# A change to a kernel

A Trainium2 kernel in raw Bass. Each change is traced through the code before it is run; then its result is given, and at the end why.

## The inputs

From the reference program:

~~~python
D_MODEL = 1024
BATCH = 1
SEQ = 512
DEPTH = 1
GDN_HEADS = 4
GDN_HEAD_DIM = 128
GDN_WIDTH = GDN_HEADS * GDN_HEAD_DIM
CONV_WIDTH = 4
GDN_CHUNK = 64
DSA_HEADS = 4
DSA_HEAD_DIM = 128
DSA_WIDTH = DSA_HEADS * DSA_HEAD_DIM
Q_RANK = 256
KV_RANK = 256
IDX_HEADS = 16
IDX_DIM = 64
IDX_TOPK_MAX = 256
Q_BLOCK = 128
REL_BUCKETS = 32
REL_MAX_DIST = 1024
PEER_HEADS = 8
PEER_KEYS = 128
PEER_EXPERTS = PEER_KEYS * PEER_KEYS
PEER_KEY_DIM = 256
PEER_TOPK = 16
PEER_BLOCK = 128
MIX_WIDTH = GDN_WIDTH + DSA_WIDTH
IN_SPLIT_SIZES = (GDN_WIDTH, GDN_WIDTH, GDN_WIDTH, GDN_WIDTH, GDN_HEADS, GDN_HEADS,
                  Q_RANK, KV_RANK, IDX_DIM, IDX_HEADS)
IN_WIDTH = sum(IN_SPLIT_SIZES)
EPS = 1e-6
F32 = jnp.float32
kernel_name = "hybrid_gdn_dsa_peer_block"
_drawn_inputs = setup_inputs
def setup_inputs(seed: int = 0) -> dict:
    key = jax.random.key(seed)
    ks = jax.random.split(key, 24)
    nrm = lambda k, shape, s: jax.random.normal(k, shape, F32) * s
    gain = lambda k, shape: 1.0 + 0.02 * jax.random.normal(k, shape, F32)
    dt = jnp.exp(jax.random.uniform(ks[4], (DEPTH, GDN_HEADS), F32, math.log(1e-3), math.log(1e-1)))
    return {
        "x": nrm(ks[0], (BATCH, SEQ, D_MODEL), 1.0),
        "ln1_g": gain(ks[1], (DEPTH, D_MODEL)),
        "w_in": nrm(ks[2], (DEPTH, D_MODEL, IN_WIDTH), D_MODEL ** -0.5),
        "conv_w": nrm(ks[3], (DEPTH, CONV_WIDTH, 3 * GDN_WIDTH), CONV_WIDTH ** -0.5),
        "a_log": jnp.log(jax.random.uniform(ks[5], (DEPTH, GDN_HEADS), F32, 1.0, 16.0)),
        "dt_bias": dt + jnp.log(-jnp.expm1(-dt)),
        "gdn_norm_g": gain(ks[6], (DEPTH, GDN_HEAD_DIM)),
        "q_norm_g": gain(ks[7], (DEPTH, Q_RANK)),
        "kv_norm_g": gain(ks[8], (DEPTH, KV_RANK)),
        "w_q_up": nrm(ks[9], (DEPTH, Q_RANK, DSA_WIDTH), Q_RANK ** -0.5),
        "w_qidx_up": nrm(ks[10], (DEPTH, Q_RANK, IDX_HEADS * IDX_DIM), Q_RANK ** -0.5),
        "w_kv_up": nrm(ks[11], (DEPTH, KV_RANK, 2 * DSA_WIDTH), KV_RANK ** -0.5),
        "idx_ln_g": gain(ks[12], (DEPTH, IDX_DIM)),
        "idx_ln_b": nrm(ks[13], (DEPTH, IDX_DIM), 0.02),
        "w_out": nrm(ks[14], (DEPTH, MIX_WIDTH, D_MODEL), MIX_WIDTH ** -0.5),
        "ln2_g": gain(ks[15], (DEPTH, D_MODEL)),
        "peer_w_query": nrm(ks[16], (DEPTH, D_MODEL, PEER_HEADS * PEER_KEY_DIM), D_MODEL ** -0.5),
        "peer_sub_keys_1": nrm(ks[17], (DEPTH, PEER_HEADS, PEER_KEYS, PEER_KEY_DIM // 2), (PEER_KEY_DIM // 2) ** -0.5),
        "peer_sub_keys_2": nrm(ks[18], (DEPTH, PEER_HEADS, PEER_KEYS, PEER_KEY_DIM // 2), (PEER_KEY_DIM // 2) ** -0.5),
        "peer_u": nrm(ks[19], (DEPTH, PEER_EXPERTS, D_MODEL), D_MODEL ** -0.5),
        "peer_v": nrm(ks[20], (DEPTH, PEER_EXPERTS, D_MODEL), PEER_HEADS ** -0.5),
        "rel_bias": nrm(ks[21], (REL_BUCKETS, DSA_HEADS), 0.5),
        "final_g": gain(ks[22], (D_MODEL,)),
    }
def setup_inputs(seed=0):
    import zlib
    import numpy as np
    out = dict(_drawn_inputs(seed))
    spreads = {}
    factors = {'gdn_norm_g': 21.178,
     'q_norm_g': 3.041,
     'kv_norm_g': 5.239,
     'idx_ln_g': 3.426,
     'idx_ln_b': 3.719,
     'final_g': 7.969,
     'ln2_g': 7.972}
    for name, (base, spread) in spreads.items():
        noise = np.random.default_rng([zlib.crc32(name.encode()), seed]).standard_normal(out[name].shape)
        drawn = base * np.exp(spread * noise) if base else spread * noise
        out[name] = __import__('jax').numpy.asarray(drawn.astype(out[name].dtype))
    for name, factor in factors.items():
        out[name] = (out[name] * factor).astype(out[name].dtype)
    return out
~~~

## The kernel

This version passes the check below. Parts that the changes do not touch are left out, as marked.

~~~python
from contextlib import ExitStack
import math
import numpy as np
import concourse.bass as bass
from concourse import mybir
F32 = mybir.dt.float32
F32R = mybir.dt.float32r
U32 = mybir.dt.uint32
ACT = mybir.ActivationFunctionType
ALU = mybir.AluOpType
AX = mybir.AxisListType
P = 128
T = 512
NB = T // P
D = 1024
DC = D // P
H = 4
# ... lines 18 to 21 left out
IH, IDIM = 16, 64
# ... lines 23 to 27 left out
PAD = CONV - 1
# ... lines 29 to 31 left out
NEG = -1e30
TAKEN = -3.0e38
OUT_OF_REACH = -2.0e38
C_ID, C_ONES, C_CUM, C_STRICT, C_SAME, C_HALF0, C_ANTI, C_IOTA, C_M0, C_MT = 0, 1, 2, 3, 4, 5, 7, 8, 9, 10
# ... lines 36 to 39 left out
def constants():
# ... lines 41 to 68 left out
class Tables:
    def __init__(self, nc, outer):
        self.nc = nc
        self.held = []
        self.bank = [outer.enter_context(nc.psum_tensor(f"bank{i}", [P, T], F32)) for i in range(8)]
        self.cst = outer.enter_context(nc.sbuf_tensor("cst", [P, C_N * P], F32))
        self.vec = outer.enter_context(nc.sbuf_tensor("vec", [P, V_N], F32))
# ... lines 76 to 82 left out
    def c(self, k, n=1):
        return self.cst[:, k * P:(k + n) * P]
    def per_block(self, k):
        return self.cst[:, k * P:(k + 1) * P].unsqueeze(1).to_broadcast([P, NB, P])
def blocks(ap):
    return ap.rearrange("p (b c) -> p b c", b=NB)
def pairs(eng, cuts, body):
    for k, (a, b) in enumerate(zip(cuts, cuts[1:])):
        if b - a == 1:
            body(a, k)
# ... lines 93 to 99 stand in the diff
        t.sem(f"{tag}_{k}") for k in ("w_high", "w_low", "summed", "stored", "high", "low"))
    side = side(stored) if side else {}
    if fetch:
        arrived, tables_in = [t.sem(f"{tag}_arrived{c}") for c in range(DC // 2)], t.sem(f"{tag}_tables_in")
        norm_cols = slice(0, (C_ONES + 1) * P)
    plain = ((0, 1, n // 2), lambda u, s, k: None)
    if gain is not None:
        squared, added, rooted, inverted, normed = (
            t.sem(f"{tag}_{k}") for k in ("squared", "added", "rooted", "inverted", "normed"))
    with ExitStack() as ctx:
        raw = ctx.enter_context(nc.sbuf_tensor(f"{tag}_raw", [P, 2, D], F32))
# ... lines 111 to 117 stand in the diff
        with nc.Block() as block:
            @block.sync
            def _(sp):
                def load(u, k):
                    for s in range(2):
                        if k:
                            sp.wait_ge(w_low, 2 * u + s - 1)
                        sp.dma_start(raw[:, s, :], w_d[2 * u + s]).then_inc(loaded[s], 16)
                if fetch:
                    x_d, cst_d, vec_d = fetch
                    sp.dma_start(t.cst[:, norm_cols], cst_d[:, norm_cols]).then_inc(tables_in, 16)
                    for c in range(DC // 2):
                        sp.dma_start(source[:, 2 * c:2 * c + 2, :], x_d[:, 2 * c:2 * c + 2, :]).then_inc(arrived[c], 16)
                    sp.dma_start(t.vec[:], vec_d).then_inc(tables_in, 16)
                pairs(sp, (0, 1, n // 2), load)
                if fetch:
                    rest = slice(norm_cols.stop, C_N * P)
                    sp.dma_start(t.cst[:, rest], cst_d[:, rest]).then_inc(tables_in, 16)
                    sp.wait_ge(tables_in, 48)
            @block.scalar
            def _(act):
                a = nc.scalar.activation
                cuts, other = side.get("scalar", plain)
                def w_split(u, s, first):
# ... lines 142 to 144 left out
                    a(whi[:, s, :], raw[:, s, :], ACT.Copy).then_inc(w_high, 1)
                def store(u, s):
                    if add is None:
                        act.wait_ge(summed, 2 * u + s + 1)
                        a(dest(2 * u + s), t.bank[s][:], ACT.Copy).then_inc(stored, 1)
                def pair(u, k):
# ... lines 151 to 155 left out
                    if k == 0:
                        if gain is not None:
# ... lines 158 to 160 left out
                            a(root[:, 0, :], t.bank[7][:], ACT.Ln, scale=1.0 / D,
                              bias=t.vec[:, V_EPS:V_EPS + 1]).then_inc(rooted, 1)
                            act.wait_ge(rooted, 1)
                            a(root[:, 1, :], root[:, 0, :], ACT.Exp, scale=-0.5).then_inc(inverted, 1)
                        for c in range(DC):
                            if gain is not None:
                                act.wait_ge(normed, c + 1)
                            a(hi[:, c, :], y[:, c, :], ACT.Copy).then_inc(high, 1)
                if gain is not None:
                    for c in range(DC):
                        if fetch and c % 2 == 0:
                            act.wait_ge(arrived[c // 2], 16)
                        a(y[:, c, :], source[:, c, :], ACT.Square).then_inc(squared, 1)
# ... lines 174 to 177 left out
            def _(dve):
# ... lines 179 to 184 left out
                def store(u, s):
                    if add is not None:
                        dve.wait_ge(summed, 2 * u + s + 1)
                        nc.vector.tensor_tensor(dest(2 * u + s), add(2 * u + s), t.bank[s][:],
                                                ALU.add).then_inc(stored, 1)
# ... lines 190 to 209 left out
            def _(pe):
# ... lines 211 to 234 left out
def convolution(t, proj, conv, sq, root):
# ... lines 236 to 240 left out
    def side(stored):
        def vector(u, s, k):
            if k in (1, 2):
                j = 2 * (u - 1) + s
                for tap in range(CONV):
                    weight = v[:, bass.ds(V_CONV + j * CONV + tap, 1)]
                    if tap == 0:
                        nc.vector.wait_ge(stored, j + 1)
                        nc.vector.tensor_scalar(conv[:, j, :], proj[:, j, 0:T], weight, None,
                                                ALU.mult).then_inc(taps, 1)
                    else:
                        nc.vector.wait_ge(taps, CONV * j + tap)
                        nc.vector.scalar_tensor_tensor(conv[:, j, :], proj[:, j, tap:tap + T], weight, conv[:, j, :],
                                                       ALU.mult, ALU.add).then_inc(taps, 1)
            elif k == 3:
# ... lines 256 to 259 left out
                nc.vector.scalar_tensor_tensor(conv[:, j, :], conv[:, j, :], v[:, bass.ds(V_QK + j, 1)],
                                               root[:, s, :], ALU.mult, ALU.mult).then_inc(normed, 1)
        def scalar(u, s, k):
            if k in (2, 3, 4):
                j = 2 * (u - 2) + s
                nc.scalar.wait_ge(taps, CONV * (j + 1))
                nc.scalar.activation(conv[:, j, :], conv[:, j, :], ACT.Silu).then_inc(silu, 1)
                if k == 2:
                    nc.scalar.wait_ge(silu, j + 1)
                    nc.scalar.activation(sq[:, j, :], conv[:, j, :], ACT.Square).then_inc(squared, 1)
            if k in (4, 5):
                j = 2 * (u - 1) + s
                nc.scalar.wait_ge(stored, j + 1)
                z = proj[:, j, PAD:PAD + T]
                nc.scalar.activation(z, z, ACT.Silu).then_inc(silu, 1)
            if k in (4, 5, 6):
# ... lines 276 to 279 left out
                nc.scalar.activation(root[:, s, :], t.bank[2 + s][:], ACT.Sqrt,
                                     bias=v[:, V_EPS:V_EPS + 1]).then_inc(rooted, 1)
# ... lines 282 to 284 left out
                nc.tensor.wait_ge(squared, j + 1)
                if k == 3:
                    nc.tensor.wait_ge(rooted, j - 1)
                nc.tensor.matmul(t.bank[2 + s][:], t.c(C_ONES), sq[:, j, :], start=True,
                                 stop=True).then_inc(sumsq, 1)
        return {"vector": ((0, 1, NQKV, NQKV + 1, NPAIR), vector),
# ... lines 291 to 304 stand in the diff
            return ctx.enter_context(nc.sbuf_tensor("gdn_" + name, shape, F32))
        keyed = sb("keyed", [P, 2 * H, T])
        sq = sb("sq", [P, 2 * H, T])
        ab = sb("ab", [P, NB, 8])
        small = sb("small", [P, 16, 16])
        ghalf = sb("ghalf", [P, 2, 16])
# ... lines 311 to 316 left out
        qk = conv[:, 0:2 * H]
        kbg, kdec, vb = keyed[:, 0:H], keyed[:, H:2 * H], conv[:, 2 * H:3 * H]
# ... lines 319 to 322 left out
        csq = tmp[:, 6, :]
        lsq = at
        latent = [proj[:, CQ0 + i, PAD:PAD + T] for i in range(4)]
        keys_i = proj[:, KI0, PAD:PAD + T]
        sm = [small[:, i, :] for i in range(16)]
        xa, nx, z, u1, lnu, eq, rat, sp_, g, ebb, beta, gcol, eg_col, egam, beg, ea = sm
# ... lines 329 to 334 stand in the diff
                def link(ins):
                    chain[0] += 1
                    ins.then_inc(s["chain"], 1)
                    dve.wait_ge(s["chain"], chain[0])
                tt_, ts = nc.vector.tensor_tensor, nc.vector.tensor_scalar
                stt = nc.vector.scalar_tensor_tensor
                dve.wait_ge(s["ab_t"], 1)
                link(nc.vector.tensor_copy(ab[:], blocks(t.bank[7][:])[:, :, 0:8]))
                r3 = lambda ap: ap.rearrange("p (b h) -> p b h", h=H)
                link(tt_(r3(xa), ab[:, :, 0:H], v[:, V_DTB:V_DTB + H].unsqueeze(1).to_broadcast([P, NB, H]), ALU.add))
                link(ts(nx, xa, -1.0, None, ALU.mult))
                tt_(nx, nx, xa, ALU.min).then_inc(s["ab"], 1)
                dve.wait_ge(s["exps"], 3)
                ts(u1, z, 1.0, None, ALU.add).then_inc(s["u1"], 1)
                dve.wait_ge(s["u1"], 1)
                link(ts(eq, u1, 1.0, None, ALU.is_equal))
                link(stt(rat, u1, -1.0, eq, ALU.add, ALU.add))
                link(nc.vector.reciprocal(rat, rat))
                link(tt_(rat, rat, z, ALU.mult))
                dve.wait_ge(s["log"], 1)
                link(tt_(lnu, lnu, eq, ALU.add))
                link(tt_(rat, rat, lnu, ALU.mult))
                link(stt(sp_, xa, 0.0, rat, ALU.max, ALU.add))
                tt_(r3(g), r3(sp_), ea[:, 0:H].unsqueeze(1).to_broadcast([P, NB, H]), ALU.mult).then_inc(s["chain"], 1)
                chain[0] += 1
                dve.wait_ge(s["chain"], chain[0])
                ts(g, g, -1.0, None, ALU.mult).then_inc(s["g"], 1)
# ... lines 362 to 369 left out
                tt_(beg, beta, eg_col, ALU.mult).then_inc(s["beg"], 1)
                dve.wait_ge(s["beg"], 1)
                def spread(h):
                    tt_(blocks(gl), t.per_block(C_CUM), by_block(g)(h), ALU.mult).then_inc(s["gl"], 1)
                def differences(h):
                    dve.wait_ge(s["grow"], h + 1)
                    link(tt_(blocks(dif), blocks(t.bank[0][:]), by_block(gcol)(h), ALU.subtract))
                    ts(pos, dif, 0.0, None, ALU.max).then_inc(s["dif"], 1)
                    ts(neg, dif, 0.0, None, ALU.min).then_inc(s["dif"], 1)
                def first_level(h):
# ... lines 380 to 383 left out
                    tt_(blocks(tt[:, h, :]), t.per_block(C_ID), blocks(tt[:, h, :]), ALU.subtract).then_inc(s["prep"], 1)
                spread(0)
                for h in range(H):
# ... lines 387 to 392 left out
                    tt_(blocks(vb[:, h, :]), blocks(t.bank[2][:]), by_block(beta)(h), ALU.mult).then_inc(s["taken"], 1)
# ... lines 394 to 403 left out
                    tt_(am[h % 2], t.bank[3][:], dn, ALU.mult).then_inc(s["a"], 1)
                    tt_(attn[:, h, :], t.bank[4][:], dt, ALU.mult).then_inc(s["qk"], 1)
# ... lines 406 to 408 left out
                for level in range(1, LEVELS):
                    for h in range(H):
                        if level > 1:
                            dve.wait_ge(s["x"], H * (level - 2) + h + 1)
                        tt_(blocks(mt_u[:, h, :]), blocks(at[:, h, :]), t.per_block(C_MT + level),
                            ALU.mult).then_inc(s["mt"], 1)
# ... lines 415 to 458 left out
            def _(act):
# ... lines 460 to 494 left out
                for n in range(NCH):
# ... lines 496 to 501 left out
                    if n in (2, 3, 4):
                        k, width = n - 2, (RANK, RANK, IDIM)[n - 2]
                        act.wait_ge(s["lsum"], k + 1)
                        a(log_inv[k], t.bank[1 + k][:], ACT.Ln, scale=1.0 / width,
                          bias=v[:, V_EPS:V_EPS + 1]).then_inc(s["llog"], 1)
# ... lines 507 to 522 left out
            def _(pe):
# ... lines 524 to 601 left out
                for n in range(NCH):
# ... lines 603 to 623 left out
                    if n == 0:
                        pe.wait_ge(s["u"], H)
                        mm(t.bank[0][:], t.c(C_SAME), keys_i, start=True, stop=True).then_inc(s["mean"], 1)
                    if n in (1, 2):
                        pe.wait_ge(s["lsq"], 2 * n)
                        mm(t.bank[n][:], ones, lsq[:, 2 * n - 2, :], start=True, stop=False)
                        mm(t.bank[n][:], ones, lsq[:, 2 * n - 1, :], start=False, stop=True).then_inc(s["lsum"], 1)
                    if n == 3:
                        pe.wait_ge(s["csq"], 1)
                        mm(t.bank[3][:], t.c(C_SAME), csq, start=True, stop=True).then_inc(s["lsum"], 1)
                for h in range(H):
                    pe.wait_ge(s["osq"], h + 1)
                    if h == 1:
                        pe.wait_ge(s["llog"], 1)
# ... lines 638 to 659 stand in the diff
        kin = proj[:, KI0, PAD:PAD + T]
        slid = sb("slid", [P, H, T])
        up = sb("up", [P, NUP, T])
        vt = sb("vt", [P, NB, H * P])
        bias = sb("bias", [P, H, T])
        w_idx = sb("w_idx", [P, NB, IH])
        relu = sb("relu", [P, 2, T])
        score = sb("score", [P, NB, T])
        best = sb("best", [P, 8])
        pr, prt = sb("pr", [P, 2, T]), sb("prt", [P, 2, T])
        lg = sb("lg", [P, 2, T])
        peak, total = sb("peak", [P, 2]), sb("total", [P, 2])
        units = [(b, h) for b in range(NB) for h in range(H)]
        with nc.Block() as block:
            @block.sync
            def _(sp):
# ... lines 676 to 682 stand in the diff
                sp.wait_ge(s["strip_out"], 16)
                for h in range(H):
                    sp.dma_start(slid[:, h, :], bass.AP(strip_d.tensor, h * W, [[1, P], [1, T]])).then_inc(s["slid"], 16)
# ... lines 686 to 694 stand in the diff
                    for i in range(IH):
                        act.wait_ge(s["dots"], n + 1)
                        if n >= 2:
# ... lines 698 to 703 stand in the diff
                    if u >= 2:
                        act.wait_ge(s["prob_t"], u - 1)
                    a(pr[:, u % 2, 0:S], lg[:, u % 2, 0:S], ACT.Exp, bias=peak[:, u % 2:u % 2 + 1],
                      accum_out=total[:, u % 2:u % 2 + 1]).then_inc(s["exp"], 1)
                def store(u):
                    b, h = units[u]
                    act.wait_ge(s["pv"], u + 1)
                    a(mix[:, H + h, b * P:(b + 1) * P], t.bank[6 + u % 2][:, 0:P], ACT.Copy).then_inc(s["mixed"], 1)
                exps(0)
                for u, (b, h) in enumerate(units):
                    S = (b + 1) * P
                    if u + 1 < len(units):
                        exps(u + 1)
                    act.wait_ge(s["prob_t"], u + 1)
                    if u >= 2:
                        act.wait_ge(s["pv"], u - 1)
                    a(prt[:, u % 2, 0:S], t.bank[4 + u % 2][:, 0:S], ACT.Copy).then_inc(s["turned"], 1)
                    if u:
                        store(u - 1)
                store(len(units) - 1)
            @block.gpsimd
            def _(pool):
                pool.wait_ge(s["bias"], H)
                nc.gpsimd.affine_select(out=bias[:], in_=bias[:], pattern=[[0, H], [-1, T]], base=T - P,
                                        channel_multiplier=1, compare_op=ALU.is_ge, fill=NEG).then_inc(s["bias_m"], 1)
                for b in range(1, NB):
                    pool.wait_ge(s["score"], b * IH)
                    own = score[:, b, b * P:(b + 1) * P]
                    nc.gpsimd.affine_select(out=own, in_=own, pattern=[[-1, P]], base=0, channel_multiplier=1,
                                            compare_op=ALU.is_ge, fill=OUT_OF_REACH).then_inc(s["fenced"], 1)
            @block.vector
            def _(dve):
                chain = [0]
                def link(ins):
                    chain[0] += 1
                    ins.then_inc(s["chain"], 1)
# ... lines 740 to 756 stand in the diff
                    dve.wait_ge(s["relu"], n + 1)
                    if i == 0:
                        ts(score[:, b, 0:S], relu[:, n % 2, 0:S], w_idx[:, b, i:i + 1], None, ALU.mult).then_inc(s["score"], 1)
                    else:
                        dve.wait_ge(s["score"], n)
                        stt(score[:, b, 0:S], relu[:, n % 2, 0:S], w_idx[:, b, i:i + 1], score[:, b, 0:S],
                            ALU.mult, ALU.add).then_inc(s["score"], 1)
                def take_best(b, k):
                    sc = score[:, b, 0:(b + 1) * P]
                    if k == 0:
                        dve.wait_ge(s["fenced"], b)
                    link(nc.vector.max(best[:], sc))
                    link(nc.vector.match_replace(sc, best[:], sc, TAKEN))
                    if k == ROUNDS - 1:
                        ts(sc, sc, TAKEN, NEG, ALU.not_equal, ALU.mult).then_inc(s["masked"], 1)
                def logits(u):
                    b, h = units[u]
                    S, o = (b + 1) * P, (NB - 1 - b) * P
                    l = lg[:, u % 2, 0:S]
                    if u == 0:
                        dve.wait_ge(s["bias_m"], 1)
# ... lines 778 to 782 left out
                    link(stt(l, t.bank[u % 2][:, 0:S], P ** -0.5, bias[:, h, o:o + S], ALU.mult, ALU.add))
                    if b:
                        link(tt_(l, l, score[:, b, 0:S], ALU.add))
                    nc.vector.tensor_reduce(peak[:, u % 2:u % 2 + 1], l, AX.X, ALU.max, negate=True).then_inc(s["peak"], 1)
                def probabilities(u):
                    S = (units[u][0] + 1) * P
                    r = total[:, u % 2:u % 2 + 1]
                    dve.wait_ge(s["exp"], u + 1)
                    link(nc.vector.reciprocal(r, r))
                    ts(pr[:, u % 2, 0:S], pr[:, u % 2, 0:S], r, None, ALU.mult).then_inc(s["prob"], 1)
                for i in range(IH):
                    accumulate(1, i)
                for b in range(2, NB):
# ... lines 796 to 806 stand in the diff
            @block.tensor
# ... lines 808 to 824 stand in the diff
                        elif j < K0:
# ... lines 826 to 848 stand in the diff
                    for i in range(IH):
                        if n >= 4:
                            pe.wait_ge(s["relu"], n - 3)
                        rows = slice(IDIM * (i % 2), IDIM * (i % 2) + IDIM)
# ... lines 853 to 859 stand in the diff
                    b, h = units[u]
                    if u >= 2:
                        pe.wait_ge(s["peak"], u - 1)
                    mm(t.bank[u % 2][:, 0:(b + 1) * P], up[:, h, b * P:(b + 1) * P], up[:, K0 + h, 0:(b + 1) * P],
                       start=True, stop=True).then_inc(s["logits"], 1)
                def values(u):
# ... lines 866 to 869 left out
                    for k in range(b + 1):
                        last = mm(t.bank[6 + u % 2][:, 0:P], vt[:, k, h * P:(h + 1) * P], prt[:, u % 2, k * P:(k + 1) * P],
# ... lines 872 to 886 left out
def route_stage(t, qy, hi, lo, u_d, keys_d, gates_d, active_d):
# ... lines 888 to 899 left out
    with ExitStack() as ctx:
        def sb(name, shape, dt=F32):
            return ctx.enter_context(nc.sbuf_tensor("rt_" + name, shape, dt))
# ... lines 903 to 934 left out
        with nc.Block() as block:
            @block.sync
            def _(sp):
                sp.dma_start(keys, keys_d).then_inc(s["keys"], 16)
                def load(e, par, free):
                    if free:
                        sp.wait_ge(u_low, e - 1)
                    sp.dma_start(u_raw[:, par, :], u_d[e]).then_inc(ld_u[par], 16)
                def store(e, par):
                    sp.wait_ge(active, e + 1)
                    sp.dma_start(active_d[e], act_s[:, par, :]).then_inc(kept_a[par], 16)
                load(0, 0, False)
                load(1, 1, False)
                load(2, 0, True)
                load(3, 1, True)
                store(0, 0)
                with sp.Fori(2, N // 2) as i:
                    for par in range(2):
                        load(2 * i + par, par, True)
                        store(2 * i + par - 3, 1 - par)
                store(N - 3, 1)
                store(N - 2, 0)
                store(N - 1, 1)
                for par in range(2):
                    sp.wait_ge(kept_a[par], 16 * (N // 2))
            @block.scalar
            def _(act):
# ... lines 962 to 1030 left out
            def _(pool):
                def low(e, par):
                    pool.wait_ge(u_high, e + 1)
                    nc.gpsimd.tensor_tensor(u_lo[:, par, :], u_raw[:, par, :], u_hi[:, par, :].bitcast(F32),
                                            ALU.subtract).then_inc(u_low, 1)
                with pool.Fori(0, N // 2) as i:
                    for par in range(2):
                        low(2 * i + par, par)
            @block.vector
            def _(dve):
# ... lines 1041 to 1137 left out
            def _(pe):
# ... lines 1139 to 1182 left out
def value_stage(t, v_d, gates_d, active_d):
# ... lines 1184 to 1188 left out
    with ExitStack() as ctx:
        def sb(name, shape, dt=F32):
            return ctx.enter_context(nc.sbuf_tensor("va_" + name, shape, dt))
# ... lines 1192 to 1202 left out
        with nc.Block() as block:
            @block.sync
            def _(sp):
                def pair(i, q, head):
                    u = 2 * i + q
                    if not head:
                        sp.wait_ge(gated, 2 * u - 2)
                    sp.dma_start(gate[:, q], gates_d[:, :, bass.ds(2 * u, 2), :]).then_inc(ld_g[q], 16)
                    for j in range(2):
                        e = 2 * u + j
                        if not (head and q == 0):
                            sp.wait_ge(v_low, e - 1)
                        sp.dma_start(v_raw[:, j, :], v_d[:, e, :]).then_inc(ld_v[j], 16)
                        if not (head and q == 0):
                            sp.wait_ge(gated, e - 1)
                        sp.dma_start(act_s[:, j, :], active_d[e]).then_inc(ld_w[j], 16)
                run(sp, pair)
            @block.scalar
            def _(act):
                def pair(i, q, head):
                    u = 2 * i + q
                    for j in range(2):
                        e = 2 * u + j
                        act.wait_ge(ld_v[j], 16 * (u + 1))
                        if not (head and q == 0):
                            act.wait_ge(second, e - 1)
                        nc.scalar.activation(v_hi[:, j, :], v_raw[:, j, :], ACT.Copy).then_inc(v_high, 1)
                        act.wait_ge(gated, e + 1)
                        nc.scalar.activation(w_hi[:, j, :], w[:, j, :], ACT.Copy).then_inc(w_high, 1)
                run(act, pair)
            @block.vector
            def _(dve):
                def minus(out, a, high, done):
                    nc.vector.tensor_tensor(out, a, high.bitcast(F32), ALU.subtract).then_inc(done, 1)
                def pair(i, q, head):
                    u = 2 * i + q
                    dve.wait_ge(ld_g[q], 16 * (i + 1))
                    for j in range(2):
                        e = 2 * u + j
                        dve.wait_ge(ld_w[j], 16 * (u + 1))
                        chunks = [ap[:, j, :].rearrange("p (c n) -> p c n", n=CH) for ap in (w, act_s)]
                        nc.vector.tensor_tensor(chunks[0], chunks[1], gate[:, q, :, j, :], ALU.mult).then_inc(gated, 1)
                        dve.wait_ge(v_high, e + 1)
                        minus(v_lo[:, j, :], v_raw[:, j, :], v_hi[:, j, :], v_low)
                        dve.wait_ge(w_high, e + 1)
                        minus(w_lo[:, j, :], w[:, j, :], w_hi[:, j, :], w_low)
                run(dve, pair)
            @block.tensor
            def _(pe):
                mm = nc.tensor.matmul
                def slot(i, j, start=False, stop=False):
                    e = 2 * i + j
                    pe.wait_ge(v_low, e + 1)
                    pe.wait_ge(w_low, e + 1)
                    for d in range(DC):
                        bank, cols = t.bank[d][:], slice(d * P, (d + 1) * P)
                        mm(bank, v_hi[:, j, cols], w_hi[:, j, :], start=start, stop=False)
                        mm(bank, v_hi[:, j, cols], w_lo[:, j, :], start=False, stop=False)
                        last = mm(bank, v_lo[:, j, cols], w_hi[:, j, :], start=False, stop=stop)
                    last.then_inc(second, 1)
                slot(0, 0, start=True)
                slot(0, 1)
                with pe.Fori(1, N // 2 - 1) as i:
                    slot(i, 0)
                    slot(i, 1)
                slot(N // 2 - 1, 0)
                slot(N // 2 - 1, 1, stop=True)
def final_stage(t, x, gain, out_d):
# ... lines 1271 to 1273 left out
    with ExitStack() as ctx:
        sq = ctx.enter_context(nc.sbuf_tensor("final_sq", [P, DC, T], F32))
# ... lines 1276 to 1278 left out
        with nc.Block() as block:
            @block.sync
            def _(sp):
                for c in range(DC):
                    sp.wait_ge(normed, c + 1)
                    sp.dma_start(out_d[:, c, :], y[:, c, :]).then_inc(stored, 16)
                sp.wait_ge(stored, 16 * DC)
            @block.scalar
            def _(act):
                a = nc.scalar.activation
                for c in range(DC):
                    act.wait_ge(added, c + 1)
                    a(sq[:, c, :], x[:, c, :], ACT.Square).then_inc(squared, 1)
                act.wait_ge(summed, 1)
                a(log[:], t.bank[0][:], ACT.Ln, scale=1.0 / D, bias=t.vec[:, V_EPS:V_EPS + 1]).then_inc(logged, 1)
                act.wait_ge(logged, 1)
                a(inv[:], log[:], ACT.Exp, scale=-0.5).then_inc(inverted, 1)
            @block.tensor
            def _(pe):
                for c in range(DC):
                    pe.wait_ge(squared, c + 1)
                    last = nc.tensor.matmul(t.bank[0][:], t.c(C_ONES), sq[:, c, :],
                                            start=c == 0, stop=c == DC - 1)
                last.then_inc(summed, 1)
            @block.vector
            def _(dve):
                for c in range(DC):
                    nc.vector.tensor_tensor(x[:, c, :], x[:, c, :], t.bank[c][:], ALU.add).then_inc(added, 1)
                dve.wait_ge(added, DC)
                dve.wait_ge(inverted, 1)
                for c in range(DC):
                    nc.vector.scalar_tensor_tensor(y[:, c, :], x[:, c, :], t.vec[:, gain + c:gain + c + 1],
                                                   inv[:], ALU.mult, ALU.mult).then_inc(normed, 1)
def build(nc, a):
    with ExitStack() as outer:
        t = Tables(nc, outer)
        x = outer.enter_context(nc.sbuf_tensor("x_stream", [P, DC, T], F32))
        with ExitStack() as mixers:
# ... lines 1317 to 1322 stand in the diff
                    with nc.Block() as block:
                        @block.vector
                        def _(dve):
                            nc.vector.memset(proj[:, :, 0:PAD], 0.0).then_inc(zeroed, 1)
# ... lines 1327 to 1339 stand in the diff
                lo = split.enter_context(nc.sbuf_tensor("mix_lo", [P, DC, T], F32R))
                project_stage(t, "out", a["w_out"], DC, mix, None, hi, lo, lambda i: x[:, i, :],
                              add=lambda i: x[:, i, :])
        t.free_semaphores()
        with ExitStack() as peer:
            hi = peer.enter_context(nc.sbuf_tensor("h2_hi", [P, DC, T], F32R))
            lo = peer.enter_context(nc.sbuf_tensor("h2_lo", [P, DC, T], F32R))
            with ExitStack() as route:
                qy = route.enter_context(nc.sbuf_tensor("qy", [P, 2 * PH, T], F32))
                project_stage(t, "query", a["w_query"], 2 * PH, x, V_LN2, hi, lo, lambda i: qy[:, i, :])
                route_stage(t, qy, hi, lo, a["u"], a["keys"], a["gates"], a["active"])
# ... lines 1351 to 1392 left out
def kernel(**inputs):
# ... lines 1394 to 1399 left out
    a["strip"] = nc.dram_tensor("strip_scratch", (H, T + P), F32).ap()
# ... lines 1401 to 1406 left out
~~~

## The check

Each version is built for the chip and then run in the instruction-level simulator with its race detector on. The run must end, and the outputs must be finite and agree with the reference within bounds. A version can fail by a data race, a semaphore race, a deadlock, NaN or inf, wrong values, a read of memory that it has not written, or a refusal by the build. The simulator fills memory that was never written with NaN and refuses most reads of bytes that still belong to an earlier tile.

## Change 1, to the kernel above

~~~diff
--- before.py
+++ after.py
@@ -93,7 +93,7 @@
         else:
             with eng.Fori(a, b) as u:
                 body(u, k)
-def project_stage(t, tag, w_d, n, source, gain, hi, lo, dest, add=None, side=None, fetch=None):
+def project_stage(t, tag, w_d, n, source, gain, hi, lo, dest, add=None, side=None, y=None, fetch=None):
     nc = t.nc
     loaded = [t.sem(f"{tag}_loaded{s}") for s in range(2)]
     w_high, w_low, summed, stored, high, low = (
@@ -111,7 +111,8 @@
         whi = ctx.enter_context(nc.sbuf_tensor(f"{tag}_whi", [P, 2, D], F32R))
         wlo = ctx.enter_context(nc.sbuf_tensor(f"{tag}_wlo", [P, 2, D], F32R))
         if gain is not None:
-            y = ctx.enter_context(nc.sbuf_tensor(f"{tag}_y", [P, DC, T], F32))
+            if y is None:
+                y = ctx.enter_context(nc.sbuf_tensor(f"{tag}_y", [P, DC, T], F32))
             root = ctx.enter_context(nc.sbuf_tensor(f"{tag}_root", [P, 2, T], F32))
         else:
             y = source
@@ -291,14 +292,14 @@
                 "scalar": ((0, 1, 2, NQKV, NQKV + 1, NQKV + 2, NQKV + 3, NPAIR), scalar),
                 "tensor": ((0, 1, NQKV, NQKV + 1, NPAIR - 1, NPAIR), tensor)}
     return side
-def delta_stage(t, proj, conv, mix):
+def delta_stage(t, proj, conv, mix, wqi, wqi_d):
     nc = t.nc
     s = {n: t.sem("gdn_" + n) for n in (
         "chain", "ab_t", "ab", "exps", "u1", "log",
         "g", "beta", "cums", "g_col", "decays", "beg", "gl", "grow", "dif", "exp3", "dmask", "tiles_t", "kk",
         "taken", "qk", "a", "a_t", "at", "prep", "mt", "x", "xs", "tx", "level", "uw_t", "u", "w", "zero",
         "ws", "vnew", "out", "o_copy", "ds", "state", "osq", "ossq", "olog", "oinv", "mixed",
-        "lsq", "mean", "centred", "csq", "lsum", "llog", "linv", "latents", "kin")}
+        "wqi", "lsq", "mean", "centred", "csq", "lsum", "llog", "linv", "latents", "kin")}
     v = t.vec
     with ExitStack() as ctx:
         def sb(name, shape):
@@ -329,6 +330,10 @@
         def by_block(ap):
             return lambda h: ap.rearrange("p (b h) -> p b h", h=H)[:, :, h:h + 1].to_broadcast([P, NB, P])
         with nc.Block() as block:
+            @block.sync
+            def _(sp):
+                sp.dma_start(wqi[:], wqi_d).then_inc(s["wqi"], 16)
+                sp.wait_ge(s["wqi"], 16)
             @block.vector
             def _(dve):
                 chain = [0]
@@ -638,22 +643,24 @@
                     if h >= 2:
                         pe.wait_ge(s["olog"], h - 1)
                     mm(t.bank[h % 2][:], ones, sq[:, h, :], start=True, stop=True).then_inc(s["ossq"], 1)
-def sparse_stage(t, proj, mix, wq_d, wqi_d, wkv_d, rel_d, buckets_d, strip_d):
+def sparse_stage(t, proj, mix, wqi, wq_d, wkv_d, rel_d, buckets_d, strip_d):
     nc = t.nc
     s = {n: t.sem("dsa_" + n) for n in (
-        "chain", "wq", "wqi", "wkv", "rel", "w_t", "w", "up", "up_out", "v_up", "v_out", "strip", "strip_s", "strip_out", "slid", "flip",
+        "chain", "wq", "wkv", "rel", "w_t", "w", "up", "up_out", "v_up", "v_out", "strip", "strip_s", "strip_out", "slid", "flip",
         "bias", "bias_m", "dots", "relu", "score", "fenced", "masked", "logits", "centre", "peak", "exp", "prob",
         "prob_t", "turned", "pv", "mixed")}
     v = t.vec
     NUP = H + IH // 2 + H
     QI0, K0 = H, H + IH // 2
+    order = list(range(QI0, K0)) + list(range(QI0)) + list(range(K0, NUP))
+    dots = (NB - 1) * IH
     W = T + P
     ROUNDS = TOPK // 8
     assert ROUNDS == IH == 4 * H
     with ExitStack() as ctx:
         def sb(name, shape):
             return ctx.enter_context(nc.sbuf_tensor("dsa_" + name, shape, F32))
-        wq, wqi = sb("wq", [P, 2, H * P]), sb("wqi", [P, 2, IH * IDIM])
+        wq = sb("wq", [P, 2, H * P])
         wkv = sb("wkv", [P, 2, 2, H * P])
         rel, buckets, strip = sb("rel", [BUCKETS, H]), sb("buckets", [BUCKETS, W]), sb("strip", [H, W])
         lat = proj[:, CQ0:CQ0 + 4, PAD:PAD + T]
@@ -676,7 +683,6 @@
                 sp.dma_start(rel[:], rel_d).then_inc(s["rel"], 16)
                 sp.dma_start(buckets[:], buckets_d).then_inc(s["rel"], 16)
                 sp.dma_start(wq[:], wq_d).then_inc(s["wq"], 16)
-                sp.dma_start(wqi[:], wqi_d).then_inc(s["wqi"], 16)
                 sp.dma_start(wkv[:], wkv_d).then_inc(s["wkv"], 16)
                 sp.wait_ge(s["strip_s"], 2)
                 sp.dma_start(strip_d, strip[:]).then_inc(s["strip_out"], 16)
@@ -686,9 +692,11 @@
             @block.scalar
             def _(act):
                 a = nc.scalar.activation
-                for j in range(NUP):
-                    act.wait_ge(s["up"], j + 1)
-                    a(up[:, j, :], t.bank[j % 4][:], ACT.Copy).then_inc(s["up_out"], 1)
+                def take_up(n):
+                    act.wait_ge(s["up"], n + 1)
+                    a(up[:, order[n], :], t.bank[n % 4][:], ACT.Copy).then_inc(s["up_out"], 1)
+                for n in range(IH // 2):
+                    take_up(n)
                 n = 0
                 for b in range(1, NB):
                     S = (b + 1) * P
@@ -698,6 +706,14 @@
                             act.wait_ge(s["score"], n - 1)
                         a(relu[:, n % 2, 0:S], t.bank[n % 4][:, 0:S], ACT.Relu).then_inc(s["relu"], 1)
                         n += 1
+                for h in range(H):
+                    act.wait_ge(s["flip"], h + 1)
+                    a(bias[:, h, :], t.bank[6 + h % 2][:], ACT.Copy).then_inc(s["bias"], 1)
+                for n in range(IH // 2, NUP):
+                    take_up(n)
+                for b in range(NB):
+                    act.wait_ge(s["v_up"], b + 1)
+                    a(vt[:, b, :], t.bank[4 + b % 2][:], ACT.Copy).then_inc(s["v_out"], 1)
                 def exps(u):
                     S = (units[u][0] + 1) * P
                     act.wait_ge(s["peak"], u + 1)
@@ -740,17 +756,11 @@
                     dve.wait_ge(s["chain"], chain[0])
                 tt_, ts = nc.vector.tensor_tensor, nc.vector.tensor_scalar
                 stt = nc.vector.scalar_tensor_tensor
+                dve.wait_ge(s["w_t"], 1)
+                ts(w_idx[:], blocks(t.bank[7][:])[:, :, 8:8 + IH], IH ** -0.5 * IDIM ** -0.5, None, ALU.mult).then_inc(s["w"], 1)
                 dve.wait_ge(s["strip"], 1)
                 nc.vector.tensor_copy(strip[:, 0:T], t.bank[4][0:H, :]).then_inc(s["strip_s"], 1)
                 nc.vector.tensor_copy(strip[:, T:W], t.bank[5][0:H, 0:P]).then_inc(s["strip_s"], 1)
-                dve.wait_ge(s["w_t"], 1)
-                ts(w_idx[:], blocks(t.bank[7][:])[:, :, 8:8 + IH], IH ** -0.5 * IDIM ** -0.5, None, ALU.mult).then_inc(s["w"], 1)
-                for b in range(NB):
-                    dve.wait_ge(s["v_up"], b + 1)
-                    nc.vector.tensor_copy(vt[:, b, :], t.bank[4 + b % 2][:]).then_inc(s["v_out"], 1)
-                for h in range(H):
-                    dve.wait_ge(s["flip"], h + 1)
-                    nc.vector.tensor_copy(bias[:, h, :], t.bank[6 + h % 2][:]).then_inc(s["bias"], 1)
                 dve.wait_ge(s["w"], 1)
                 def accumulate(b, i):
                     n, S = (b - 1) * IH + i, (b + 1) * P
@@ -796,11 +806,10 @@
                     for i in range(IH):
                         accumulate(b, i)
                         take_best(b - 1, i)
+                for k in range(ROUNDS):
+                    take_best(NB - 1, k)
                 logits(0)
                 for u in range(len(units)):
-                    if u < 2 * H:
-                        for k in range(2):
-                            take_best(NB - 1, 2 * u + k)
                     if u + 1 < len(units):
                         logits(u + 1)
                     probabilities(u)
@@ -808,17 +817,13 @@
             def _(pe):
                 mm, tr = nc.tensor.matmul, nc.tensor.transpose
                 ident, ones = t.c(C_ID), t.c(C_ONES)
-                pe.wait_ge(s["rel"], 32)
-                mm(t.bank[4][0:H, :], rel[:], buckets[:, 0:T], start=True, stop=True)
-                mm(t.bank[5][0:H, 0:P], rel[:], buckets[:, T:W], start=True, stop=True).then_inc(s["strip"], 1)
                 for b in range(NB):
                     last = tr(t.bank[7][:, b * P:(b + 1) * P], proj[:, AB0, PAD + b * P:PAD + (b + 1) * P], ident)
                 last.then_inc(s["w_t"], 1)
-                for j in range(NUP):
-                    if j in (0, QI0, K0):
-                        pe.wait_ge(s["wq" if j < QI0 else "wqi" if j < K0 else "wkv"], 16)
-                    if j >= 4:
-                        pe.wait_ge(s["up_out"], j - 3)
+                def up_project(n):
+                    j = order[n]
+                    if n >= 4:
+                        pe.wait_ge(s["up_out"], n - 3)
                     for c in range(2):
                         if j < QI0:
                             left, right = wq[:, c, j * P:(j + 1) * P], lat[:, c, :]
@@ -826,23 +831,14 @@
                             left, right = wqi[:, c, (j - QI0) * P:(j - QI0 + 1) * P], lat[:, c, :]
                         else:
                             left, right = wkv[:, c, 0, (j - K0) * P:(j - K0 + 1) * P], lat[:, 2 + c, :]
-                        last = mm(t.bank[j % 4][:], left, right, start=c == 0, stop=c == 1)
+                        last = mm(t.bank[n % 4][:], left, right, start=c == 0, stop=c == 1)
                     last.then_inc(s["up"], 1)
-                pe.wait_ge(s["strip_s"], 2)
-                for b in range(NB):
-                    if b >= 2:
-                        pe.wait_ge(s["v_out"], b - 1)
-                    for c in range(2):
-                        last = mm(t.bank[4 + b % 2][:], lat[:, 2 + c, b * P:(b + 1) * P], wkv[:, c, 1, :],
-                                  start=c == 0, stop=c == 1)
-                    last.then_inc(s["v_up"], 1)
-                pe.wait_ge(s["w"], 1)
-                for h in range(H):
-                    pe.wait_ge(s["slid"], 16 * H)
-                    if h >= 2:
-                        pe.wait_ge(s["bias"], h - 1)
-                    mm(t.bank[6 + h % 2][:], t.c(C_ANTI), slid[:, h, :], start=True, stop=True).then_inc(s["flip"], 1)
-                pe.wait_ge(s["up_out"], NUP)
+                for n in range(IH // 2):
+                    up_project(n)
+                pe.wait_ge(s["rel"], 32)
+                mm(t.bank[4][0:H, :], rel[:], buckets[:, 0:T], start=True, stop=True)
+                mm(t.bank[5][0:H, 0:P], rel[:], buckets[:, T:W], start=True, stop=True).then_inc(s["strip"], 1)
+                pe.wait_ge(s["up_out"], IH // 2)
                 n = 0
                 for b in range(1, NB):
                     S = (b + 1) * P
@@ -853,7 +849,26 @@
                         mm(t.bank[n % 4][:, 0:S], up[rows, QI0 + i // 2, b * P:(b + 1) * P], kin[rows, 0:S],
                            start=True, stop=True).then_inc(s["dots"], 1)
                         n += 1
-                pe.wait_ge(s["relu"], n)
+                pe.wait_ge(s["w"], 1)
+                pe.wait_ge(s["slid"], 16 * H)
+                for h in range(H):
+                    if h >= 2:
+                        pe.wait_ge(s["bias"], h - 1)
+                    mm(t.bank[6 + h % 2][:], t.c(C_ANTI), slid[:, h, :], start=True, stop=True).then_inc(s["flip"], 1)
+                pe.wait_ge(s["relu"], dots)
+                pe.wait_ge(s["wq"], 16)
+                pe.wait_ge(s["wkv"], 16)
+                for n in range(IH // 2, NUP):
+                    up_project(n)
+                pe.wait_ge(s["strip_s"], 2)
+                for b in range(NB):
+                    if b >= 2:
+                        pe.wait_ge(s["v_out"], b - 1)
+                    for c in range(2):
+                        last = mm(t.bank[4 + b % 2][:], lat[:, 2 + c, b * P:(b + 1) * P], wkv[:, c, 1, :],
+                                  start=c == 0, stop=c == 1)
+                    last.then_inc(s["v_up"], 1)
+                pe.wait_ge(s["up_out"], NUP)
                 pe.wait_ge(s["bias"], H)
                 pe.wait_ge(s["v_out"], NB)
                 def logits(u):
@@ -1317,6 +1332,7 @@
             mix = mixers.enter_context(nc.sbuf_tensor("mix", [P, 2 * H, T], F32))
             with ExitStack() as inner:
                 proj = inner.enter_context(nc.sbuf_tensor("proj", [P, NPROJ, PAD + T + 1], F32))
+                wqi = inner.enter_context(nc.sbuf_tensor("w_qidx", [P, 2, IH * IDIM], F32))
                 with ExitStack() as gdn:
                     conv = gdn.enter_context(nc.sbuf_tensor("conv", [P, QKV_T, T], F32))
                     zeroed = t.sem("pad_zeroed")
@@ -1327,13 +1343,12 @@
                     with ExitStack() as split:
                         hi = split.enter_context(nc.sbuf_tensor("h1_hi", [P, DC, T], F32R))
                         lo = split.enter_context(nc.sbuf_tensor("h1_lo", [P, DC, T], F32R))
-                        conv_sq = split.enter_context(nc.sbuf_tensor("conv_sq", [P, 2 * H, T], F32))
+                        h1 = split.enter_context(nc.sbuf_tensor("h1", [P, DC, T], F32))
                         conv_root = split.enter_context(nc.sbuf_tensor("conv_root", [P, 2, T], F32))
                         project_stage(t, "in", a["w_in"], NPROJ, x, V_LN1, hi, lo, lambda i: proj[:, i, PAD:PAD + T],
-                                      side=convolution(t, proj, conv, conv_sq, conv_root),
-                                      fetch=(a["x"], a["constants"], a["vectors"]))
-                    delta_stage(t, proj, conv, mix)
-                sparse_stage(t, proj, mix, a["w_q_up"], a["w_qidx_up"], a["w_kv_up"], a["rel_bias"],
+                                      side=convolution(t, proj, conv, h1, conv_root), y=h1, fetch=(a["x"], a["constants"], a["vectors"]))
+                    delta_stage(t, proj, conv, mix, wqi, a["w_qidx_up"])
+                sparse_stage(t, proj, mix, wqi, a["w_q_up"], a["w_kv_up"], a["rel_bias"],
                              a["buckets"], a["strip"])
             with ExitStack() as split:
                 hi = split.enter_context(nc.sbuf_tensor("mix_hi", [P, DC, T], F32R))
~~~

### Trace

1. The hunks, in order.
- `project_stage` gains a parameter `y=None` and allocates `{tag}_y` only if none is given.
- `delta_stage` gains `wqi`, `wqi_d`, a semaphore "wqi" and a sync body with one DMA.
- `sparse_stage` loses its own `wqi` tile, DMA and semaphore, and gains `order` and `dots`.
- The sparse scalar body becomes: eight `take_up`, 48 relus, four bias copies from banks 6/7, eight more `take_up`, four `vt` copies from banks 4/5.
- The sparse vector body moves `w_idx` ahead of `strip`, loses the `vt` and `bias` copies, and runs the last `take_best` rounds before `logits(0)`.
- The sparse tensor body becomes: bank 7 transposes, up-projections 0 to 7, strip, dots, flips, up-projections 8 to 15, values' up-projection, logits.
- `build` places `w_qidx` in `inner`, and one tile `h1` serves as both `y` and the convolution's `sq`.

2. Does the convolution overwrite `h1` while the normalised input is still needed? `sq[:, j, :]` is written at k == 2, so u = 2..5 if NQKV is 6, with j = 2(u-2)+s from 0 to 7, inside DC = 8. The write follows `wait_ge(taps, CONV * (j + 1))`. The taps follow `wait_ge(stored, j + 1)`, and `stored` follows `summed`. The first sum should need every chunk of `hi` and `lo`, which are made from `y`. The tensor lines that wait on `low` are left out, so that last link is not shown, but nothing printed contradicts it.

3. Who writes `wqi` before the sparse stage reads it? `sp.dma_start(wqi[:], wqi_d).then_inc(s["wqi"], 16)` writes it in the delta block, and `sp.wait_ge(s["wqi"], 16)` holds the sync queue until the full 16. The Trainium skill's DMA page says that the full 16 means all data has landed. The sparse block starts after that block ends, and `w_qidx` lives in `inner` across both. The missing wait in `up_project` is therefore covered.

4. Space: `wqi` is 2*1024*4 = 8192 bytes per partition, newly live in the projection and delta stages. The projection drops a 16 KiB tile. The delta total depends on left-out tiles and cannot be formed. Semaphores: one name moves between two stages of the same scope, so the count is unchanged.

5. Banks 0 to 3 in the new tensor order. `order` is 4..11, 0..3, 12..15. For n = 4 the wait is `up_out` >= 1, which frees bank 0; for n = 7 it is 4. Before the dots, `wait_ge(s["up_out"], IH // 2)` waits for 8, so all four banks are read and `up[:, 4..11]` is written. Dot n = 4 waits for relu 1; dot 47 waits for relu 44. Then relu `dots` = 48 is awaited before projection n = 8 enters bank 0. Projection 12 waits for `up_out` >= 9, the copy of projection 8. These reuse waits name the right reader each time.

6. Banks 4 to 7. The strip matmuls write 4 and 5, and `strip_s` >= 2 precedes the `vt` matmuls. Bank 7 is read for `w_idx`, and `wait_ge(s["w"], 1)` precedes the flips. Flip 2 waits for bias 1 and flip 3 for bias 2. `vt` block 2 waits for `v_out` 1. The moved scalar copies read PSUM and write SBUF, legal for that engine. No bank conflict appears.

7. Can the queues all advance? The scalar queue now performs the bias copies only after the loop over b = 1..3, that is after relu n = 47. Every relu with n >= 2 first executes `act.wait_ge(s["score"], n - 1)`. Who else needs `bias`? The gpsimd body, which the diff leaves alone, begins with `pool.wait_ge(s["bias"], H)`, and only afterwards runs the loop that increments `fenced`.

8. First trips on the vector queue: `accumulate(1, i)` for i = 0..15 takes relu 1..16 and brings `score` to 16. Scalar keeps pace: relu 15 needs score 14, relu 16 needs 15. For b = 2, i = 0, `accumulate(2, 0)` has n = 16, waits for relu 17 and raises `score` to 17. Next comes `take_best(1, 0)`. With k == 0 it executes `dve.wait_ge(s["fenced"], b)`, b = 1.

9. Is `fenced` able to reach 1? The pool must pass `bias` >= 4 first. `bias` is incremented only by the four scalar copies `a(bias[:, h, :], ...)`, since the vector copies were removed. Scalar, with score at 17, passes relu 17 (needs 16) and relu 18 (needs 17). Relu 19 needs score 18, which is `accumulate(2, 1)`, behind the blocked `take_best(1, 0)` on the vector queue. Scalar stops at relu 19, well before the bias copies.

10. Could the tensor queue free anything? It waits at dot n = 22 for relu 19, reached only after 19 relus, n = 0..18. Those complete, so dot 22 issues; dot 23 waits for relu 20 and stops. The flips stand after the dots and are not issued either. Even an issued flip would not help, because the scalar queue is in order and its copy stands behind relu 19. Sync finishes its slid loads and offers no increment of `bias`, `fenced` or `score`.

11. The cycle is closed: vector waits on `fenced`, pool on `bias`, scalar on `score`, and vector would supply `score`. In the old order the bias copies stood on the vector queue before `accumulate`, so pool could pass at once; moving them behind the relus ties the loop. The later part, with `take_best(3, k)` waiting for `fenced` 3 before `logits(0)`, is never reached.

12. Weighing: the `h1` sharing and the moved `wqi` load look ordered, the delta space sum stays open, and bank reuse is guarded. The cycle depends on fixed queue order and counts, so it occurs on every schedule. The forecast is a stop in the sparse stage with four engines waiting on each other.

Verdict before the run: it deadlocks (chance of passing: 2 in 100).

### Result

The version deadlocked.

~~~text
DeadlockException: Deadlock detected!
simulate(): machine quiescent with 43 timeline(s) still parked — deadlock:
  core 0 I-2230: parked on SemWait { wait: SyncWait { sync_type: semaphore, id: 200, ant_name: Some("dsa_score"), wait_mode: sem_ge_imm, wait_value: Some(18), wait_reg: None }, receive_overhead_ns: 8 }
  core 0 I-2476: parked on SemWait { wait: SyncWait { sync_type: semaphore, id: 196, ant_name: Some("dsa_bias"), wait_mode: sem_ge_imm, wait_value: Some(4), wait_reg: None }, receive_overhead_ns: 8 }
  core 0 I-2547: parked on SemWait { wait: SyncWait { sync_type: semaphore, id: 201, ant_name: Some("dsa_fenced"), wait_mode: sem_ge_imm, wait_value: Some(1), wait_reg: None }, receive_overhead_ns: 7 }
  core 0 I-3079: parked on SemWait { wait: SyncWait { sync_type: semaphore, id: 199, ant_name: Some("dsa_relu"), wait_mode: sem_ge_imm, wait_value: Some(20), wait_reg: None }, receive_overhead_ns: 29 }
[cut]
~~~

## Trying a fix

Step 11 of the trace found this cycle. The message matches it: `dsa_score` 18 is the scalar wait, `dsa_bias` 4 the pool's, `dsa_fenced` 1 the vector's, `dsa_relu` 20 the tensor queue's. The pool must fence before it waits for `bias`; that keeps the changed order.

~~~diff
--- before.py
+++ after.py
@@ -740,7 +740,4 @@
             @block.gpsimd
             def _(pool):
-                pool.wait_ge(s["bias"], H)
-                nc.gpsimd.affine_select(out=bias[:], in_=bias[:], pattern=[[0, H], [-1, T]], base=T - P,
-                                        channel_multiplier=1, compare_op=ALU.is_ge, fill=NEG).then_inc(s["bias_m"], 1)
                 for b in range(1, NB):
                     pool.wait_ge(s["score"], b * IH)
@@ -748,4 +745,7 @@
                     nc.gpsimd.affine_select(out=own, in_=own, pattern=[[-1, P]], base=0, channel_multiplier=1,
                                             compare_op=ALU.is_ge, fill=OUT_OF_REACH).then_inc(s["fenced"], 1)
+                pool.wait_ge(s["bias"], H)
+                nc.gpsimd.affine_select(out=bias[:], in_=bias[:], pattern=[[0, H], [-1, T]], base=T - P,
+                                        channel_multiplier=1, compare_op=ALU.is_ge, fill=NEG).then_inc(s["bias_m"], 1)
             @block.vector
             def _(dve):
~~~

The fences now wait only for `score` 16, 32 and 48, which precede the vector waits for `fenced` 1, 2 and 3. All 48 relus can finish, then the four bias copies, and `bias_m` still precedes `logits(0)`. The two selects touch different tiles, and no count or space changes. The remaining risk is a fault hidden behind the stop, such as a left-out wait in `logits` or `values`; the printed bank waits look complete. Chance of passing: 92 in 100.

The patched version passed the check.

The run confirms that the sparse stage finishes and the outputs agree; the patched version was not run on a chip. The patch cures the cycle and keeps every part of the change. Moving flips and bias copies back before the dots would also open the circle, but would undo part of the change. The forecast's left-out waits in `logits` and `values` were named only as a risk.

## Why change 1 failed

The rule comes from the code: each queue meets its waits in program order, and here the waits form a circle. Before the change the bias copies stood on the vector queue ahead of `accumulate`, so the pool's first wait needed nothing that stood behind a fence. A chip would hang too (not run): the Trainium skill's page on debugging hangs names an unsatisfiable set of semaphore waits as a usual cause.

The trace in hindsight. The forecast was right and by the real cause. Steps 7 to 11 decided it, step 9 above all.

Step 12 is false in "four engines waiting on each other": the circle has three, vector, pool and scalar. Tensor only waits on scalar's relus; dots up to n = 22 were issued, so relu n = 19 had its `dots` 20.

Step 2 rested on left-out tensor lines, and step 4 left the delta space sum open. The patched version keeps both the shared `h1` and the early `wqi` unchanged and passed, so for the checker these doubts are settled, as is the bank reuse of steps 5 and 6.

To carry over. When instructions that increment a semaphore move to a later place, on their own engine's queue or on another's, follow every wait on that semaphore, in untouched bodies too, and check whether increments queued behind that wait are needed before the moved instructions can be reached.
